# A change to a kernel

A Trainium2 kernel in raw Bass. Each change is traced through the code before it is run; then its result is given, and at the end why.

## The inputs

From the reference program:

~~~python
D_MODEL = 2048
BATCH = 1
SEQ = 128
DEPTH = 1
DEC_BATCH = 1
DEC_SEQ = 256
PAST_LEN = 128
GRID_W = 64
HEAD_DIM = 128
Q_BLOCK = 128
EPS = 1e-6
ROPE_THETA = 10000.0
DA_HEADS = 4
DA_DH = HEAD_DIM // 2
LRU_WIDTH = 512
LRU_BLOCKS = 4
LRU_BS = LRU_WIDTH // LRU_BLOCKS
LRU_C = 8.0
CONV_W = 4
CONV_LEFT = 2
NA_HEADS = 4
NA_ROWS = 8
NA_COLS = 16
GQA_Q_HEADS = 4
GQA_KV_HEADS = 2
IN_SPLITS = (DA_HEADS * HEAD_DIM, DA_HEADS * HEAD_DIM, DA_HEADS * HEAD_DIM,
             LRU_WIDTH, LRU_WIDTH,
             NA_HEADS * HEAD_DIM, NA_HEADS * HEAD_DIM, NA_HEADS * HEAD_DIM,
             GQA_Q_HEADS * HEAD_DIM, GQA_KV_HEADS * HEAD_DIM, GQA_KV_HEADS * HEAD_DIM)
IN_WIDTH = sum(IN_SPLITS)
MIX_WIDTH = DA_HEADS * HEAD_DIM + LRU_WIDTH + NA_HEADS * HEAD_DIM + GQA_Q_HEADS * HEAD_DIM
FFN_HIDDEN = ((8 * D_MODEL // 3 + 255) // 256) * 256
kernel_name = "hybrid_diffusion_parallel_heads_step"
~~~

The reference program's inputs, by name, type and shape:

~~~text
x_prompt: float32 [1, 128, 2048]
x_sample: float32 [1, 256, 2048]
cache_diff_kv: float32 [1, 1, 2, 128, 4, 128]
state_rglru: float32 [1, 1, 2, 512]
cache_na_kv: float32 [1, 1, 2, 128, 4, 128]
cache_gqa_kv: float32 [1, 1, 2, 128, 2, 128]
c: float32 [1, 2048]
c_ctx: float32 [2048]
w_mod: float32 [1, 2048, 12288]
b_mod: float32 [1, 12288]
norm_g: float32 [1, 4, 2048]
w_in: float32 [1, 2048, 5120]
diff_lambda_w: float32 [1, 4, 64]
lru_conv_w: float32 [1, 4, 512]
lru_conv_b: float32 [1, 512]
lru_gate_w: float32 [1, 2, 2, 4, 128, 128]
lru_gate_b: float32 [1, 2, 2, 512]
lru_lambda: float32 [1, 2, 512]
na_rpb: float32 [1, 4, 15, 31]
gqa_qk_g: float32 [1, 2, 128]
w_out: float32 [1, 2048, 2048]
w_ffn_in: float32 [1, 2048, 11264]
w_ffn_out: float32 [1, 5632, 2048]
~~~

## The kernel

This version passes the check below. Parts that the changes do not touch are left out, as marked.

~~~python
from contextlib import ExitStack
import numpy as np
import concourse.bass as bass
from concourse import mybir
F32 = mybir.dt.float32
F32R = mybir.dt.float32r
ALU = mybir.AluOpType
ACT = mybir.ActivationFunctionType
AX_X = mybir.AxisListType.X
P = 128
D = 2048
CTX, LAT = 128, 256
TB = (CTX + LAT) // P
T = CTX + LAT
KD = D // P
NC = 512
KG = 4
HD = 128
IN_W = 5120
IN_N = IN_W // NC
FFN = 5632
FFN_N = FFN // NC
FK = FFN // P
MOD_N = 6 * D // NC
EPS = 1e-6
LAM_INIT = 0.8 - 0.6 * 1.0
# ... lines 27 to 30 left out
RING = 2
HK = KG // 2
KH = KD // 2
KG2 = FK // KG
EARLY = 4
IN_STEPS = IN_N * KG
OUT_N = D // NC
OUT_KG = [1, 3, 0, 2]
STEPS = IN_STEPS + OUT_N * KG
# ... lines 40 to 64 left out
PLAN = tile_plan()
N_TILES = len(PLAN)
TILE = {key: t for t, key in enumerate(PLAN)}
# ... lines 68 to 73 left out
SH_M, SC_M, G_M, SH_F, SC_F, G_F = (KD * j for j in range(6))
# ... lines 75 to 90 left out
        for tb in range(TB):
# ... lines 92 to 122 left out
def build(nc, wst, xt_d, x_p, x_s, cdiff, state, cna, cgqa, c, c_ctx, b_mod, norm_g, lam_w, conv_w,
# ... lines 124 to 130 left out
    H0 = HI0 + RING * KG * NC * 4
    U0 = H0 + 2 * KD * T * 4
    P0 = U0 + FK * T * 4
    def at(name, shape, off, dt=F32):
        return nc.alloc_sbuf_tensor_at(name, shape, dt, offset=base + off)
    x_sb = at("x_sb", [P, TB, D], X0)
# ... lines 137 to 153 left out
    nabias = at("nabias", [P, 4, 2, 4, GRID_W], U0 + 12288)
    kvC = at("kvC", [P, 2, 512], U0 + 20480)
    rows_st = at("rows_st", [8, P], X0 + 15872)
    raw = at("raw", [P, RAW, KG, NC], RW0)
    whi = at("whi", [P, 2 * RING, HK * NC], HI0, F32R)
    wlo = at("wlo", [P, 2 * RAW, HK * NC], RW0, F32R)
    h_hi = at("h_hi", [P, KD, T], H0, F32R)
    h_lo = at("h_lo", [P, KD, T], H0 + KD * T * 4, F32R)
    j_hi = [at(f"j_hi{s}", [P, KG, T], H0 + s * 12288, F32R) for s in range(2)]
# ... lines 163 to 173 stand in the diff
    rows2 = at("rows2", [P, P], U0 + 57856)
    silu = at("silu", [P, 2, 2, KD], U0 + 58368)
    U = at("U", [P, IN_N, TB, NC], U0)
    pool_t = at("pool_t", [P, 768], U0 + 61440)
    gw = at("gw", [P, 4, P], U0 + 64512)
    y1 = [at(f"y1_{n}", [P, TB, NC], off) for n, off in enumerate((U0, U0 + 61440, U0 + 6144, U0 + 36864))]
    y1p = y1[0:3] + [at("y1p_3", [P, TB, NC], X0 + 16384)]
    h3T = at("h3T", [P, FK, T], U0)
    ident = at("ident", [P, P], P0)
# ... lines 183 to 187 left out
    modrow = at("modrow", [P, NC], P0 + 3072)
    diag = at("diag", [P, KG, P], P0 + 3072)
    smalls = at("smalls", [P, 184], P0 + 5120)
    sm_at = [0]
    def small(name, n):
# ... lines 193 to 199 stand in the diff
    neglam, lamt = small("neglam", 1), small("lamt", 4)
    ssA, rsA = small("ssA", 12), small("rsA", 12)
    nds, negh = small("nds", 18), small("negh", 18)
    mxt, negm, psm, prc, cfa = small("mxt", 4), small("negm", 4), small("psm", 8), small("prc", 8), small("cfa", 1)
    spt = small("spt", 32)
    NG, CW, CB, GB, LL, ST = 0, 64, 80, 84, 100, 108
    with ExitStack() as ctx:
        ps = [ctx.enter_context(nc.psum_tensor(f"ps{b}", [P, NC], F32)) for b in range(8)]
        sem = lambda name: ctx.enter_context(nc.semaphore(name))
        raw_in = [sem(f"raw_in{s}") for s in range(RAW)]
        w_hi, w_lo, w_used, m_used = sem("w_hi"), sem("w_lo"), sem("w_used"), sem("m_used")
        par_in, par2_in, x_in, tab_in = sem("par_in"), sem("par2_in"), sem("x_in"), sem("tab_in")
        xp_zero = sem("xp_zero")
        sp_a, sp_e = sem("sp_a"), sem("sp_e")
        par_t, par_cp = sem("par_t"), sem("par_cp")
        silu_t, stat_ok = sem("silu_t"), sem("stat_ok")
        sq_done, rs_done, xn_done = sem("sq_done"), sem("rs_done"), sem("xn_done")
        sq_sum, ms_ps, ms_ok, dg3_ok, rb_ps = sem("sq_sum"), sem("ms_ps"), sem("ms_ok"), sem("dg3_ok"), sem("rb_ps")
        xt_ps = sem("xt_ps")
        h_f, h_hs, h_ls = sem("h_f"), sem("h_hs"), sem("h_ls")
        stat_z, mod_row, mod_tr = sem("stat_z"), sem("mod_row"), sem("mod_tr")
        mod_col, acc_ps, part_a, part_d, u_done, y_done = (sem(n) for n in ("mod_col", "acc_ps", "part_a", "part_d", "u_done", "y_done"))
        l_setup, gw_in = sem("l_setup"), sem("gw_in")
        l_tr, l_xp, l_xc = sem("l_tr"), sem("l_xp"), sem("l_xc")
        l_gate, l_tanh, l_q, l_a, l_tq = sem("l_gate"), sem("l_tanh"), sem("l_q"), sem("l_a"), sem("l_tq")
        l_s, l_mu = sem("l_s"), sem("l_mu")
        l_g1, l_g2, l_gg, l_y = sem("l_g1"), sem("l_g2"), sem("l_gg"), sem("l_y")
        dch, pch = sem("dch"), sem("pch")
        rpb_w, bias_in, bias_ok, nd_sq = sem("rpb_w"), sem("bias_in"), sem("bias_ok"), sem("nd_sq")
        kvd_in, kva_in, kvc_in = sem("kvd_in"), sem("kva_in"), sem("kvc_in")
        lam_p, lam_e, lam_ok = sem("lam_p"), sem("lam_e"), sem("lam_ok")
        rope_ok, mb_hi, mb_lo = sem("rope_ok"), sem("mb_hi"), sem("mb_lo")
        st_t, st_cp = sem("st_t"), sem("st_cp")
        sc_ps, mx, ex, pr = sem("sc_ps"), sem("mx"), sem("ex"), sem("pr")
        t_ps, t_cp, pv_ps, o_ev = sem("t_ps"), sem("t_cp"), sem("pv_ps"), sem("o_ev")
# ... lines 235 to 241 stand in the diff
        stored = sem("stored")
        block = ctx.enter_context(nc.Block())
        def u1(tb, col, w):
            return U[:, col // NC, tb, col % NC:col % NC + w]
        def u3(col, w):
            return U[:, col // NC, :, col % NC:col % NC + w]
# ... lines 248 to 271 left out
        def used(*key):
            return 2 * GEMM_NO[TILE[key]] + 2
# ... lines 274 to 287 left out
        def _(sp):
            sp.dma_start(rows1[0:16, :], c.rearrange("a (k p) -> (a k) p", p=P)).then_inc(par_in, 16)
            sp.dma_start(rows1[16:32, :], c_ctx.rearrange("(k p) -> k p", p=P)).then_inc(par_in, 16)
            sp.dma_start(rows1[32:128, :], b_mod.rearrange("a (k p) -> (a k) p", p=P)).then_inc(par_in, 16)
            sp.dma_start(ident[:, :], ident_d).then_inc(par_in, 16)
            for t in range(N_TILES):
                if t >= RAW:
                    if t - RAW in GEMM_NO:
                        sp.wait_ge(w_used, 2 * GEMM_NO[t - RAW] + 2)
                    else:
                        sp.wait_ge(m_used, MOD_NO[t - RAW] + 1)
                if PLAN[t] in GATES_AT:
                    i = GATES_AT[PLAN[t]]
                    if i:
# ... lines 302 to 307 stand in the diff
                t = TILE[key]
                g = GEMM_NO[t]
                act.wait_ge(raw_in[t % RAW], 16 * (t // RAW + 1))
                for b in range(2):
                    if g >= RING:
                        act.wait_ge(w_used, 2 * (g - RING) + b + 1)
                    nc.scalar.activation(whi[:, 2 * (g % RING) + b], raw[:, t % RAW, HK * b:HK * b + HK].rearrange("p k n -> p (k n)"),
                                         ACT.Copy).then_inc(w_hi, 1)
            def rows_out(m):
# ... lines 317 to 319 left out
                nc.scalar.activation(modrow[:, :], ps[mod_bank(m)][:, :], ACT.Copy).then_inc(mod_row, 1)
            def acc_ready(s, tb):
                if tb < TB - 1:
                    act.wait_ge(acc_ps, 2 * ENDS[s] + tb + 1)
                else:
                    act.wait_ge(w_used, used(*step_key(s)))
            def part_out(s):
                for tb in range(TB):
                    acc_ready(s, tb)
                    nc.scalar.activation(U[:, s, tb, :], ps[in_bank(s, tb)][:, :], ACT.Copy).then_inc(part_a, 1)
            def u_out(n, tbs):
                for tb in tbs:
                    acc_ready(last_step(n), tb)
                    nc.scalar.activation(U[:, n, tb, :], ps[in_bank(last_step(n), tb)][:, :], ACT.Copy).then_inc(u_done, 1)
# ... lines 334 to 344 left out
            nc.scalar.activation(pc1[:, :], ps[4][:, 0:128], ACT.Copy).then_inc(par_cp, 1)
            act.wait_ge(par_cp, 1)
            nc.scalar.activation(silu[:, 0].rearrange("p j k -> p (j k)"), pc1[:, 0:32], ACT.Tanh,
                                 scale=0.5).then_inc(silu_t, 1)
            act.wait_ge(par_t, 2)
            nc.scalar.activation(pc2[:, 0:116], ps[5][:, 0:116], ACT.Copy).then_inc(par_cp, 1)
            act.wait_ge(sp_a, 1)
            nc.scalar.activation(spt[:, 8:16], spt[:, 0:8], ACT.Exp, scale=-1.0).then_inc(sp_e, 1)
            act.wait_ge(x_in, 16)
            for q in range(4):
                nc.scalar.activation(sq[:, KG * q:KG * q + KG, :], xT[:, KG * q:KG * q + KG, :], ACT.Square).then_inc(sq_done, 1)
            def h_high(ks, done, src):
                for k in ks:
                    act.wait_ge(h_f, done + k + 1)
                    nc.scalar.activation(h_hi[:, k, :], src[:, k, :], ACT.Copy).then_inc(h_hs, 1)
# ... lines 360 to 376 left out
            def lru_gates(i):
                for g in range(4):
                    d, kind = g % 2, g // 2
                    act.wait_ge(l_gate, i * 4 + g + 1)
                    nc.scalar.activation((RT, II)[kind][d][:, 0:LW], ps[4 + g][:, 0:LW], ACT.Tanh,
                                         bias=hb[:, i + 8 * d + 4 * kind:i + 8 * d + 4 * kind + 1],
                                         scale=0.5).then_inc(l_tanh, 1)
# ... lines 384 to 392 left out
            def norm_squares(heads, col, sl0, done):
                for a in range(TB * heads):
                    if done + a >= 6:
                        act.wait_ge(nd_sq, done + a - 5)
                    nc.scalar.activation(pool_t[:, P * ((done + a) % 6):P * ((done + a) % 6) + P], u1(a // heads, col + a % heads * HD, HD),
                                         ACT.Square, accum_out=nds[:, sl0 + a:sl0 + a + 1]).then_inc(nd_sq, 1)
            def t_out(task):
# ... lines 400 to 416 left out
                nc.scalar.activation(dst, ps[6][:, 0:w], ACT.Copy).then_inc(t_cp, 1)
            def exponent(u):
# ... lines 419 to 424 left out
                for j in range(nsoft(kind)):
                    ins = nc.scalar.activation(probs(u, j)[:, 0:w],
                                               probs(u, j)[:, 0:w] if local else ps[score_bank(u, j)][:, 0:w], ACT.Exp,
                                               bias=negm[:, 2 * (u % 2) + j:2 * (u % 2) + j + 1],
                                               scale=1.0 if local else (0.125 if kind == "A" else HD ** -0.5),
                                               accum_out=psm[:, 2 * (u % 4) + j:2 * (u % 4) + j + 1])
                ins.then_inc(ex, 1)
            def group_out(s, tb):
# ... lines 433 to 438 left out
                elif s < IN_STEPS + OUT_N:
# ... lines 440 to 446 left out
                    nc.scalar.activation(y1p[n][:, tb, :], ps[tb][:, :], ACT.Copy).then_inc(y_part, 1)
                elif s >= STEPS - OUT_N:
                    n = s % OUT_N
                    act.wait_ge(y_add, TB * (s - IN_STEPS - OUT_N) + tb + 1)
                    if n == 0 and tb == 0:
# ... lines 452 to 458 stand in the diff
                    if task[0] in ("P", "K", "Q"):
                        t_out(task)
                if s < STEPS - OUT_N:
                    group_out(s, tb)
                for what, u in GAPS[g]:
                    if what == "S":
                        exponent(u)
                for what, u in GAPS[g]:
                    if what == "V" and UNITS[u][0] == "A":
                        a = u - A0
                        act.wait_ge(o_ev, u + 1)
                        if a >= 3:
                            act.wait_ge(ss_ok, a - 2)
                        nc.scalar.activation(junk[a % 3][:, :], q_of(u), ACT.Square, accum_out=ssA[:, a:a + 1]).then_inc(ss_ok, 1)
                if g == TB * IN_STEPS - 1:
                    act.wait_ge(st_t, 1)
                    nc.scalar.activation(rows_st[0:8, :], ps[3][0:8, 0:P], ACT.Copy).then_inc(st_cp, 1)
                if g in CONV:
                    kind, h = CONV[g]
                    act.wait_ge(cv_ps, CONV_NO[kind, h] + 1)
                    nc.scalar.activation(h_hi[:, KBASE[kind] + h, :], ps[3][:, 0:T], ACT.Copy).then_inc(cv_hi, 1)
                if s >= STEPS - OUT_N:
                    group_out(s, tb)
            for s in range(STEPS):
# ... lines 483 to 502 left out
                if s == EARLY * KG:
                    act.wait_ge(lam_p, 1)
                    nc.scalar.activation(lamt[:, 2:4], lamt[:, 0:2], ACT.Exp).then_inc(lam_e, 1)
# ... lines 506 to 509 left out
                if s in (IN_STEPS - 2, IN_STEPS - 1):
                    act.wait_ge(w_used, used("in", IN_N - 1, 1))
                    for n in range(2 * (s % 2), 2 * (s % 2) + 2):
                        nc.scalar.activation(h_hi[:, 4 + n, :].rearrange("p (t f) -> p t f", f=P),
                                             u3(BX + n * P, P), ACT.Copy).then_inc(mb_hi, 1)
                if s >= EARLY * KG:
                    gap(s, 0)
                    gap(s, 1)
            def y_out(y, n, last):
                act.wait_ge(w_used, last)
# ... lines 520 to 533 stand in the diff
                if f + 1 < FK:
                    hi("up", f + 1, 0)
                act.wait_ge(w_used, used("up", f, 0))
                nc.scalar.activation(h3T[:, f, :], ps[2 * (f % 4)][:, 0:T], ACT.Tanh, scale=0.5).then_inc(s_tanh, 1)
                if f + 1 < FK:
                    hi("up", f + 1, 1)
            for n in range(4):
                for q in range(KG2):
                    hi("down", n, q)
                    v = n * KG2 + q
                    if n == 0:
                        act.wait_ge(h3_ok, KG * q + KG)
                    if v < 2:
                        act.wait_ge(w_used, used("up", FK - 1, 1))
                    else:
                        act.wait_ge(w_used, used("down", (v - 2) // KG2, (v - 2) % KG2))
# ... lines 550 to 556 stand in the diff
                g = GEMM_NO[t]
                for b in range(2):
                    pe.wait_ge(w_lo, 2 * g + b + 1)
                    yield b, whi[:, 2 * (g % RING) + b], wlo[:, 2 * (t % RAW) + b]
            def mod_tile(m, kg):
                t = TILE[("mod", m, kg)]
                if kg == 0 and m >= 2:
                    pe.wait_ge(mod_col, m if m >= 8 else m - 1)
                pe.wait_ge(raw_in[t % RAW], 16 * (t // RAW + 1))
                for kk in range(KG):
                    k = KG * kg + kk
                    ins = nc.tensor.matmul(ps[mod_bank(m)][32 * kk:32 * kk + 32, :], stat[:, 2 * k:2 * k + 32], raw[:, t % RAW, kk, :],
                                           start=(kg == 0), stop=(kg == KG - 1), tile_position=(0, 32 * kk),
                                           skip_group_check=True)
# ... lines 571 to 576 left out
            def rows_tile(key, kg, bank, xh, xl, k_last):
                for b, wh, wl in halves(TILE[key]):
                    for kk in range(HK):
                        k = KG * kg + HK * b + kk
                        cols = slice(kk * NC, (kk + 1) * NC)
                        for tb in range(TB):
                            xs = slice(tb * P, (tb + 1) * P)
                            acc = ps[bank + tb][:, :]
                            nc.tensor.matmul(acc, xh[:, kk + HK * b, xs], wh[:, cols], start=(k == 0), stop=False)
                            nc.tensor.matmul(acc, xl[:, kk + HK * b, xs], wh[:, cols], start=False, stop=False)
# ... lines 587 to 592 stand in the diff
                    if e < 0:
                        return
                    if e < EARLY:
                        pe.wait_ge(part_a, TB * e + tb + 1)
                    else:
# ... lines 598 to 605 left out
                else:
                    pe.wait_ge(y_add, TB * (s - IN_STEPS - OUT_N - 1) + tb + 1)
# ... lines 608 to 614 left out
            def step_tile(s, mid, gap):
                kg = step_key(s)[2]
                parts = list(halves(TILE[step_key(s)]))
                alone = s < EARLY * KG or s >= IN_STEPS
                first, last = alone or kg == 0, alone or kg == KG - 1
                for tb in range(TB):
                    bank_freed(s, tb)
                    xs = slice(tb * P, (tb + 1) * P)
                    acc = ps[in_bank(s, tb)][:, :]
                    for b, wh, wl in parts:
                        for kk in range(HK):
                            k = KG * kg + HK * b + kk
                            cols = slice(kk * NC, (kk + 1) * NC)
# ... lines 628 to 633 left out
                        if tb == TB - 1:
                            ins.then_inc(w_used, 1)
                        elif tb == 0 and b == 0 and mid is not None and s < EARLY * KG:
                            mod_turn(mid)
                    if last and tb < TB - 1:
                        ins.then_inc(acc_ps, 1)
                    if tb == 0 and mid is not None and s >= EARLY * KG:
                        mod_turn(mid)
# ... lines 642 to 651 stand in the diff
            nc.tensor.transpose(ps[5][:, 0:116], rows2[0:116, :], ident[0:116, 0:116]).then_inc(par_t, 1)
            pe.wait_ge(stat_ok, 1)
            pe.wait_ge(stat_z, 1)
            for kg in range(KG):
                mod_tile(0, kg)
            pe.wait_ge(sq_sum, 1)
            nc.tensor.matmul(ps[0][:, 0:T], ones[:, :], sq[:, 0, :], start=True, stop=True).then_inc(ms_ps, 1)
# ... lines 659 to 666 left out
            pe.wait_ge(xn_done, 4)
# ... lines 668 to 716 left out
            def scores(u):
# ... lines 718 to 724 left out
                for j in range(nsoft(kind)):
                    part = slice(64 * j, 64 * j + 64) if kind == "A" else slice(0, P)
# ... lines 727 to 766 left out
            def gains(idx):
# ... lines 768 to 772 left out
                elif idx < 8:
                    pe.wait_ge(y_g, 3 * (n - 1))
                else:
                    pe.wait_ge(y_g, 3 * n)
                nc.tensor.matmul(ps[gain_bank(idx)][:, :], ones[:, :], diag[:, :, :].rearrange("p f n -> p (f n)"),
                                 start=True, stop=True).then_inc(g_ps, 1)
            def gap(g):
                for what, n in GAPS[g]:
                    if what == "V":
                        values(n)
                    elif what == "P":
                        p_transposes(n)
                    elif what == "K":
                        keys_turn(n)
                    elif what == "Q":
                        queries_turn(n)
                    else:
                        scores(n)
                if g == TB * IN_STEPS - 1:
                    pe.wait_ge(l_y, 4)
                    pe.wait_ge(mod_col, 22)
                    nc.tensor.transpose(ps[3][0:8, 0:P], stc[:, :], ident[:, :]).then_inc(st_t, 1)
                if g in CONV:
                    turn_back(*CONV[g])
                if g >= TB * (STEPS - OUT_N) and g % TB < 2:
                    gains(2 * (g // TB - STEPS + OUT_N) + g % TB)
            for s in range(STEPS):
# ... lines 800 to 802 left out
                for kg in kgs:
                    mod_tile(m, kg)
                step_tile(s, m if KG - 1 in kgs else None, gap)
                i, phase = (s - EARLY * KG + 1) // 3, (s - EARLY * KG + 1) % 3
                if 0 <= i < 4 and phase == 0:
                    lru_turn(i)
# ... lines 809 to 815 stand in the diff
            def up(k, bank, w, xs, first, last):
                return nc.tensor.matmul(ps[bank][:, 0:T], w[:, k % KH * P:(k % KH + 1) * P], xs[:, k, :], start=first, stop=last)
            def up_k(k, bank, wh, wl):
                up(k, bank, wh, h_hi, k == 0, False)
                up(k, bank, wh, h_lo, False, False)
                return up(k, bank, wl, h_hi, False, k == KD - 1)
            first = [list(halves(TILE[("up", 0, part)])) for part in range(2)]
            for k in range(KD):
                pe.wait_ge(h_ls, KD + k + 1)
                for part in range(2):
                    b, wh, wl = first[part][k // KH]
                    ins = up_k(k, part, wh, wl)
                    if part == 0 and k % KH == KH - 1:
                        ins.then_inc(w_used, 1)
                if k + 5 < KD:
                    x_transpose(k + 5)
            ins.then_inc(w_used, 2)
            for f in range(1, FK):
                for part in range(2):
                    if f >= 4 and part == 0:
                        pe.wait_ge(h3_ok, f - 3)
                    for b, wh, wl in halves(TILE[("up", f, part)]):
                        for k in range(KH * b, KH * b + KH):
                            ins = up_k(k, 2 * (f % 4) + part, wh, wl)
                        ins.then_inc(w_used, 1)
            for n in range(4):
                if n >= 2:
                    pe.wait_ge(y_done, n - 1)
                for q in range(KG2):
                    v = n * KG2 + q
# ... lines 846 to 851 stand in the diff
        @block.vector
        def _(dve):
            count = [0]
            def link(ins):
                count[0] += 1
                ins.then_inc(dch, 1)
                dve.wait_ge(dch, count[0])
            V = nc.vector
            def lo(*key):
                t = TILE[key]
                g = GEMM_NO[t]
                for b in range(2):
                    dve.wait_ge(w_hi, 2 * g + b + 1)
                    V.tensor_tensor(wlo[:, 2 * (t % RAW) + b], raw[:, t % RAW, HK * b:HK * b + HK].rearrange("p k n -> p (k n)"),
                                    whi[:, 2 * (g % RING) + b].bitcast(F32), ALU.subtract).then_inc(w_lo, 1)
# ... lines 867 to 887 left out
            dve.wait_ge(sq_done, 2)
            link(V.tensor_tensor(sq[:, 0:4, :], sq[:, 0:4, :], sq[:, 4:8, :], ALU.add))
            dve.wait_ge(sq_done, 3)
            link(V.tensor_tensor(sq[:, 0:4, :], sq[:, 0:4, :], sq[:, 8:12, :], ALU.add))
            dve.wait_ge(sq_done, 4)
# ... lines 893 to 898 left out
            V.tensor_reduce(xss[:, :], dsel[:, :, :], AX_X, ALU.add).then_inc(ms_ok, 1)
            dve.wait_ge(rs_done, 1)
# ... lines 901 to 949 left out
            def part_add(s):
                n, kg = in_step(s)
# ... lines 952 to 971 left out
            def lru_decay(i):
                for d in range(2):
                    dve.wait_ge(l_tanh, i * 4 + d + 1)
                    sp = sp4[:, 4 * d + i:4 * d + i + 1]
# ... lines 976 to 1004 left out
            def row_max(u):
# ... lines 1006 to 1008 left out
                scale = 0.125 if kind == "A" else HD ** -0.5
                for j in range(nsoft(kind)):
# ... lines 1011 to 1013 left out
                    if kind == "C" and tb > 0:
                        dve.wait_ge(t_ps, probs_free(u))
                        dve.wait_ge(bias_ok, 1)
                        src, scale = probs(u, 0)[:, 0:w], 1.0
# ... lines 1018 to 1042 left out
            def group_add(s, tb):
# ... lines 1044 to 1048 left out
                else:
                    dve.wait_ge(w_used, used(*step_key(s)))
                if j == 1:
                    dve.wait_ge(y_part, TB * n + tb + 1)
                else:
                    dve.wait_ge(y_add, TB * (s - IN_STEPS - 2 * OUT_N) + tb + 1)
# ... lines 1055 to 1059 left out
            def gap(s, tb):
                g = TB * s + tb
                for what, u in GAPS[g]:
                    if what == "V":
                        evict(u)
                for what, u in GAPS[g]:
                    if what == "S":
                        row_max(u)
                group_add(s, tb)
                for what, u in GAPS.get(g - 1, []):
                    if what == "S":
                        weights_of(u)
                if g in A_SCALE:
                    h = A_SCALE[g]
                    dve.wait_ge(ra_ok, 1)
                    for a in range(TB * h, TB * h + TB):
                        o = q_of(A0 + a)
                        V.tensor_scalar(o, o, rsA[:, a:a + 1], 1.0 - LAM_INIT, ALU.mult, ALU.mult).then_inc(oa_sc, 1)
                if g in CONV:
                    kind, h = CONV[g]
                    dve.wait_ge(cv_hi, CONV_NO[kind, h] + 1)
                    k = KBASE[kind] + h
                    V.tensor_tensor(h_lo[:, k, :], ps[3][:, 0:T], h_hi[:, k, :].bitcast(F32), ALU.subtract).then_inc(cv_lo, 1)
            def diagonal(g0, n, cond, idx):
                if idx:
                    dve.wait_ge(g_ps, idx)
                for f in range(4):
                    ins = V.tensor_scalar(diag[:, f, :], ident[:, :], modc[:, g0 + 4 * n + f, cond:cond + 1], None, ALU.mult)
                ins.then_inc(dg_ok, 1)
            def y_gate(y, n, idx):
                dve.wait_ge(g_ps, idx + 2)
                for tb in range(TB):
                    dve.wait_ge(y_cp, 3 * n + tb + 1)
                    V.tensor_tensor(y[:, tb, n * NC:(n + 1) * NC], y[:, tb, n * NC:(n + 1) * NC],
                                    ps[7 if tb == 0 else 6][:, :], ALU.mult).then_inc(y_g, 1)
            def y1_gate(n, tb):
                dve.wait_ge(g_ps, 2 * n + (1 if tb == 0 else 2))
                dve.wait_ge(y_sq, TB * n + tb + 1)
                V.tensor_tensor(y1[n][:, tb, :], y1[n][:, tb, :], ps[4 + 2 * (n % 2) + (tb > 0)][:, :], ALU.mult).then_inc(y_g, 1)
            lo("in", *in_step(0))
            for s in range(STEPS):
                i, phase = (s - EARLY * KG) // 3, (s - EARLY * KG) % 3
                lru = 0 <= i < 4
                m, kgs = mod_tiles(s)
# ... lines 1104 to 1111 stand in the diff
                        y1_gate(n - 1, tb)
                if lru and phase == 0:
                    lru_conv(i)
                if KG - 1 in kgs and s < EARLY * KG:
                    mod_out(m)
# ... lines 1117 to 1130 left out
                if s in (IN_STEPS - 2, IN_STEPS - 1):
                    for b in range(2 * (s % 2), 2 * (s % 2) + 2):
                        dve.wait_ge(mb_hi, b + 1)
                        V.tensor_tensor(h_lo[:, 4 + b, :].rearrange("p (t f) -> p t f", f=P), u3(BX + b * P, P),
                                        h_hi[:, 4 + b, :].rearrange("p (t f) -> p t f", f=P).bitcast(F32),
                                        ALU.subtract).then_inc(mb_lo, 1)
                if s == IN_STEPS + 7:
                    dve.wait_ge(mod_col, 24)
                    gain(G_M, 1, False)
                    gain(SC_F, 2, True)
# ... lines 1141 to 1162 stand in the diff
                if f + 1 < FK:
                    lo("up", f + 1, 0)
                dve.wait_ge(s_tanh, f + 1)
                V.scalar_tensor_tensor(h3T[:, f, :], h3T[:, f, :], 1.0, ps[2 * (f % 4)][:, 0:T], ALU.add, ALU.mult).then_inc(s_silu, 1)
                if f + 1 < FK:
                    lo("up", f + 1, 1)
                dve.wait_ge(w_used, used("up", f, 1))
                dve.wait_ge(s_silu, f + 1)
                V.scalar_tensor_tensor(h3T[:, f, :], h3T[:, f, :], 0.5, ps[2 * (f % 4) + 1][:, 0:T], ALU.mult, ALU.mult).then_inc(h3_ok, 1)
            for n in range(4):
                for q in range(KG2):
                    v = n * KG2 + q
                    lo("down", n, q)
                    dve.wait_ge(jh, v + 1)
                    V.tensor_tensor(j_lo[v % 2][:, :, :], h3T[:, KG * q:KG * q + KG, :], j_hi[v % 2][:, :, :].bitcast(F32),
                                    ALU.subtract).then_inc(jl, 1)
                    if q == 1 and n:
# ... lines 1180 to 1191 stand in the diff
            count = [0]
            def link(ins):
                count[0] += 1
                ins.then_inc(pch, 1)
                pool.wait_ge(pch, count[0])
            G.memset(ones[:, :], 1.0)
            link(G.memset(negh[:, :], -0.5))
            def inv_rms(out, sums, n, width_):
                link(G.tensor_scalar(out, sums, 1.0 / width_, EPS, ALU.mult, ALU.add))
                return G.tensor_tensor(out, out, negh[:, 0:n], ALU.pow)
            G.memset(stat[:, 2 * KD:], 0.0).then_inc(stat_z, 1)
# ... lines 1203 to 1209 left out
            inv_rms(xrs[:, :], xss[:, :], 3, D).then_inc(rs_done, 1)
            pool.wait_ge(h_ls, KD)
            G.memset(XP[:, :], 0.0).then_inc(xp_zero, 1)
# ... lines 1213 to 1218 left out
            def halves(v, left):
                n = v.shape[-1]
                while n > left:
                    n //= 2
                    link(G.tensor_tensor(v[:, :, 0:n], v[:, :, 0:n], v[:, :, n:2 * n], ALU.add))
# ... lines 1224 to 1228 left out
            G.tensor_tensor(lamt[:, 0:2], lp[:, :, 0], lp[:, :, 1], ALU.add).then_inc(lam_p, 1)
            def norm_d(heads, col, gi, sl0, done):
                pool.wait_ge(nd_sq, done)
# ... lines 1232 to 1257 left out
            def store(dst, src):
                pool.dma_start(dst, src).then_inc(stored, 16)
                stores[0] += 16
            for n in range(4):
                pool.wait_ge(l_xp, n + 1)
                link(G.tensor_tensor(GT[:, 0:T], BGT[:, 0:T], BGT[:, 0:T], ALU.mult))
                link(G.tensor_scalar(GT[:, 0:T], GT[:, 0:T], 0.044715, 1.0, ALU.mult, ALU.add))
                G.tensor_tensor(GT[:, 0:T], GT[:, 0:T], BGT[:, 0:T], ALU.mult).then_inc(l_g1, 1)
                pool.wait_ge(l_g2, n + 1)
                link(G.tensor_scalar(GG[:, 0:T], GG[:, 0:T], 1.0, 0.5, ALU.add, ALU.mult))
# ... lines 1268 to 1273 stand in the diff
                    rope(DQ, 4, 32, 192, 320)
                    rope(DK, 2, 32, 192, 320)
                    pool.sem_inc(rope_ok, 1)
            store(o_gqa[0, 0, 0].rearrange("s h d -> s (h d)"), u1(0, DK, 256))
            store(o_gqa[0, 0, 1].rearrange("s h d -> s (h d)"), u1(0, DV, 256))
            pool.wait_ge(l_y, 4)
            pool.dma_start(kvA[:, :, :], cdiff.rearrange("b a j p h d -> p (b a j) (h d)")).then_inc(kva_in, 16)
            pool.wait_ge(u_done, TB * 2)
            rope(AQ, 8, 16, 64, 128)
            rope(AK, 8, 16, 64, 128)
            pool.sem_inc(rope_ok, 1)
# ... lines 1285 to 1293 stand in the diff
            pool.wait_ge(rpb_w, 80)
            pool.dma_start(kvC[:, :, :], cna.rearrange("b a j p h d -> p (b a j) (h d)")).then_inc(kvc_in, 16)
            for h in range(4):
                for r in range(4):
# ... lines 1298 to 1302 left out
            G.tensor_tensor(nb, nb, tables[:, 0:64].unsqueeze(1).to_broadcast([P, 32, GRID_W]), ALU.add).then_inc(bias_ok, 1)
            pool.wait_ge(u_done, TB * (IN_N - EARLY))
            store(o_na[0, 0, 0].rearrange("s h d -> s (h d)"), u1(0, CK, 512))
            store(o_na[0, 0, 1].rearrange("s h d -> s (h d)"), u1(0, CV, 512))
            pool.wait_ge(st_cp, 1)
            store(o_state.rearrange("b a d (k p) -> (b a d k) p", p=P), rows_st[0:8, :])
            pool.wait_ge(ss_ok, 12)
            link(inv_rms(rsA[:, :], ssA[:, :], 12, HD))
            pool.sem_inc(ra_ok, 1)
            pool.wait_ge(pv_ps, NU)
            pool.wait_ge(y_add, 2 * TB * OUT_N)
# ... lines 1314 to 1342 stand in the diff
        "gqa_qk_g"]
_OUTS = [(1, CTX, D), (1, LAT, D), (1, 1, 2, CTX, 4, HD), (1, 1, 2, 512), (1, 1, 2, CTX, 4, HD), (1, 1, 2, CTX, 2, HD)]
def weight_tiles(w_mod, w_in, w_out, w_ffn_in, w_ffn_out):
    def rows(w, n, kg):
        block = w[KG * P * kg:KG * P * (kg + 1), NC * n:NC * (n + 1)]
        return block.reshape(KG, P, NC).transpose(1, 0, 2).reshape(P, KG * NC)
# ... lines 1349 to 1363 left out
def shape_tables():
# ... lines 1365 to 1368 left out
    parts = [np.concatenate([mask, mask])]
# ... lines 1370 to 1395 left out
~~~

## The check

Each version is built for the chip and then run in the instruction-level simulator with its race detector on. The run must end, and the outputs must be finite and agree with the reference within bounds. A version can fail by a data race, a semaphore race, a deadlock, NaN or inf, wrong values, a read of memory that it has not written, or a refusal by the build. The simulator fills memory that was never written with NaN and refuses most reads of bytes that still belong to an earlier tile.

## Change 1, to the kernel above

~~~diff
--- before.py
+++ after.py
@@ -163,11 +163,12 @@
     j_lo = [at(f"j_lo{s}", [P, KG, T], H0 + s * 12288 + 6144, F32R) for s in range(2)]
     y2 = at("y2", [P, TB, D], H0 + KD * T * 4)
     ppad = at("ppad", [GRID_W, 4 * NA_RHO, PADW], H0 + 34816)
-    xn = at("xn", [P, 2, D], U0 + 43008)
     sq = at("sq", [P, KD, T], U0)
     xnT = at("xnT", [P, KD, T], U0 + 12288)
     ysq = at("ysq", [P, 4 * TB, NC], U0 + 12288)
-    dump = at("dump", [P, D], H0)
+    dump = at("dump", [P, 2 * TB, D // 2], H0)
+    ysd = at("ysd", [P, TB, NC], U0)
+    gate_sb = at("gate_sb", [P, 2, NC], U0 + 8192)
     dg3 = at("dg3", [P, TB, P], U0 + 2 * TB * D * 4)
     dsel = at("dsel", [P, TB, P], U0 + 2 * TB * D * 4 + 1536)
     rows1 = at("rows1", [P, P], U0 + 57344)
@@ -193,7 +194,7 @@
         sm_at[0] += n
         assert sm_at[0] <= 184
         return smalls[:, sm_at[0] - n:sm_at[0]]
-    xss, xrs = small("xss", 3), small("xrs", 3)
+    xss, xrs, xsh = small("xss", 3), small("xrs", 3), small("xsh", 6)
     yss, yrs = small("yss", 12), small("yrs", 3)
     hb, sp4 = small("hb", 16), small("sp4", 8)
     stc = small("stc", 8)
@@ -235,7 +236,8 @@
         rc_ok, ss_ok, ra_ok, oa_sc = sem("rc_ok"), sem("ss_ok"), sem("ra_ok"), sem("oa_sc")
         cv_ps, cv_hi, cv_lo = sem("cv_ps"), sem("cv_hi"), sem("cv_lo")
         dg_ok, g_ps, y_part, y_add, y_cp, y_g = (sem(n) for n in ("dg_ok", "g_ps", "y_part", "y_add", "y_cp", "y_g"))
-        y_sq, y_rs, x1_ok, x1_in = sem("y_sq"), sem("y_rs"), sem("x1_ok"), sem("x1_in")
+        y_sq, o_ps, x1_ok, x1_in = sem("y_sq"), sem("o_ps"), sem("x1_ok"), sem("x1_in")
+        out_st, gate_ok = sem("out_st"), sem("gate_ok")
         s_tanh, s_silu, h3_ok = sem("s_tanh"), sem("s_silu"), sem("h3_ok")
         jh, jl = sem("jh"), sem("jl")
         fin = sem("fin")
@@ -302,6 +304,12 @@
                         sp.wait_ge(l_gate, 4 * i)
                     sp.dma_start(gw[:, :, :], gate_w.rearrange("a d g n c e -> (a n) c (d g) e")[i]).then_inc(gw_in, 16)
                 sp.dma_start(raw[:, t % RAW].rearrange("p k n -> p (k n)"), wst[t]).then_inc(raw_in[t % RAW], 16)
+            for tb in range(TB):
+                for b in range(2):
+                    part = slice(D // 2 * b, D // 2 * (b + 1))
+                    sp.wait_ge(fin, 2 * tb + b + 1)
+                    sp.dma_start(y_p[0, :, part] if tb == 0 else y_s[0, (tb - 1) * P:tb * P, part], x_sb[:, tb, part]).then_inc(out_st, 16)
+            sp.wait_ge(out_st, 2 * TB * 16)
         @block.scalar
         def _(act):
             def hi(*key):
@@ -452,7 +460,7 @@
                         act.wait_ge(stored, 7 * 16)
                         act.wait_ge(cv_lo, 12)
                     nc.scalar.activation(ysq[:, TB * n + tb, :], y1[n][:, tb, :], ACT.Square,
-                                         accum_out=yss[:, 4 * tb + n:4 * tb + n + 1]).then_inc(y_sq, 1)
+                                         scale=D ** -0.5, accum_out=yss[:, 4 * tb + n:4 * tb + n + 1]).then_inc(y_sq, 1)
             def gap(s, tb):
                 g = TB * s + tb
                 for task in GAPS[g]:
@@ -520,14 +528,15 @@
                 for tb in range(TB):
                     b = ps[3 * (n % 2) + tb]
                     nc.scalar.activation(y[:, tb, n * NC:(n + 1) * NC], b[:, :], ACT.Copy).then_inc(y_cp, 1)
-                    ins = nc.scalar.activation(b[:, :], b[:, :], ACT.Square, accum_out=yss[:, 4 * tb + n:4 * tb + n + 1])
+                    ins = nc.scalar.activation(b[:, :], b[:, :], ACT.Square, scale=D ** -0.5,
+                                               accum_out=yss[:, 4 * tb + n:4 * tb + n + 1])
                 ins.then_inc(y_done, 1)
             gap(STEPS - 1, 2)
             for tb in range(TB):
-                act.wait_ge(x1_ok, tb + 1)
-                if tb:
-                    act.wait_ge(sq_done, 4 + tb)
-                nc.scalar.activation(dump[:, :], x_sb[:, tb, :], ACT.Square, accum_out=xss[:, tb:tb + 1]).then_inc(sq_done, 1)
+                for b in range(2):
+                    act.wait_ge(x1_ok, 2 * tb + b + 1)
+                    nc.scalar.activation(dump[:, 2 * tb + b, :], x_sb[:, tb, D // 2 * b:D // 2 * (b + 1)], ACT.Square,
+                                         scale=D ** -0.5, accum_out=xsh[:, 2 * tb + b:2 * tb + b + 1]).then_inc(sq_done, 1)
             hi("up", 0, 1)
             h_high(range(KD), KD, xnT)
             for f in range(FK):
@@ -550,7 +559,14 @@
                     nc.scalar.activation(j_hi[v % 2][:, :, :], h3T[:, KG * q:KG * q + KG, :], ACT.Copy).then_inc(jh, 1)
                     if q == 1 and n:
                         y_out(y2, n - 1, used("down", n - 1, KG2 - 1))
-            y_out(y2, 3, used("down", 3, KG2 - 1))
+            act.wait_ge(w_used, used("down", 3, 1))
+            act.wait_ge(g_ps, 16)
+            for j in range(2):
+                nc.scalar.activation(gate_sb[:, j, :], ps[7 - j][:, :], ACT.Copy).then_inc(gate_ok, 1)
+            for tb in range(TB):
+                act.wait_ge(o_ps, tb + 1)
+                nc.scalar.activation(ysd[:, tb, :], ps[3 + tb][:, :], ACT.Square, scale=D ** -0.5,
+                                     accum_out=yss[:, 4 * tb + 3:4 * tb + 4]).then_inc(y_sq, 1)
         @block.tensor
         def _(pe):
             def halves(t):
@@ -587,6 +603,19 @@
                             ins = nc.tensor.matmul(acc, xh[:, kk + HK * b, xs], wl[:, cols],
                                                    start=False, stop=(k == k_last))
                     ins.then_inc(w_used, 1)
+            def last_tile(key, kg, bank, xh, xl, k_last):
+                parts = list(halves(TILE[key]))
+                for tb in range(TB):
+                    xs = slice(tb * P, (tb + 1) * P)
+                    acc = ps[bank + tb][:, :]
+                    for b, wh, wl in parts:
+                        for kk in range(HK):
+                            k = KG * kg + HK * b + kk
+                            cols = slice(kk * NC, (kk + 1) * NC)
+                            nc.tensor.matmul(acc, xh[:, kk + HK * b, xs], wh[:, cols], start=False, stop=False)
+                            nc.tensor.matmul(acc, xl[:, kk + HK * b, xs], wh[:, cols], start=False, stop=False)
+                            ins = nc.tensor.matmul(acc, xh[:, kk + HK * b, xs], wl[:, cols], start=False, stop=(k == k_last))
+                    ins.then_inc(o_ps, 1)
             def bank_freed(s, tb):
                 if s < EARLY * KG:
                     e = s - 2
@@ -642,10 +671,10 @@
                     gap(TB * s + tb)
             def x_transpose(k):
                 b = ps[xt_bank(k)]
-                for tb in range(TB - 1):
-                    nc.tensor.transpose(b[:, tb * P:(tb + 1) * P], xn[:, tb, k * P:(k + 1) * P], ident[:, :])
-                nc.tensor.matmul(b[:, 2 * P:T], x_sb[:, 2, k * P:(k + 1) * P], diag[:, 0, :], start=True, stop=True,
-                                 skip_group_check=True).then_inc(xt_ps, 1)
+                for tb in range(TB):
+                    ins = nc.tensor.matmul(b[:, tb * P:(tb + 1) * P], x_sb[:, tb, k * P:(k + 1) * P], diag[:, tb, :],
+                                           start=True, stop=True, skip_group_check=True)
+                ins.then_inc(xt_ps, 1)
             pe.wait_ge(par_in, 64)
             nc.tensor.transpose(ps[4][:, 0:128], rows1[:, :], ident[:, :]).then_inc(par_t, 1)
             pe.wait_ge(par2_in, 96)
@@ -809,7 +838,7 @@
                 if 0 <= i < 4 and phase == 1:
                     lru_gates(i)
             pe.wait_ge(y_g, 12)
-            pe.wait_ge(x1_ok, TB)
+            pe.wait_ge(x1_ok, 2 * TB)
             pe.wait_ge(xn_done, 4 + TB)
             for k in range(5):
                 x_transpose(k)
@@ -846,6 +875,9 @@
                     pe.wait_ge(jl, v + 1)
                     if v == 0:
                         pe.wait_ge(h3_ok, FK)
+                    if v == 4 * KG2 - 1:
+                        last_tile(("down", n, q), q, 3 * (n % 2), j_hi[v % 2], j_lo[v % 2], FK - 1)
+                        break
                     rows_tile(("down", n, q), q, 3 * (n % 2), j_hi[v % 2], j_lo[v % 2], FK - 1)
                     if q in (4, 8):
                         gains(8 + 2 * n + q // 4 - 1)
@@ -1104,8 +1136,6 @@
                 n = s - (STEPS - OUT_N)
                 if s > EARLY * KG:
                     gap(s - 1, 2)
-                if n >= 0:
-                    diagonal(G_M, n, 1, 2 * n)
                 lo(*step_key(s + 1))
                 if n > 0:
                     for tb in range(TB):
@@ -1141,22 +1171,30 @@
                     gain(G_F, 3, False)
                 if s >= EARLY * KG:
                     gap(s, 1)
-            gap(STEPS - 1, 2)
+                if -1 <= n < OUT_N - 1:
+                    diagonal(G_M, n + 1, 1, 2 * n + 2)
             dve.wait_ge(x1_in, 32)
-            for tb in range(TB):
+            def residual(tb):
                 y1_gate(3, tb)
                 dve.wait_ge(y_g, 9 + tb + 1)
                 dve.wait_ge(rs_done, 2 + tb)
                 for n in range(4):
                     x = x_sb[:, tb, n * NC:n * NC + NC]
                     ins = V.scalar_tensor_tensor(x, y1[n][:, tb, :], yrs[:, tb:tb + 1], x, ALU.mult, ALU.add)
-                ins.then_inc(x1_ok, 1)
-            for tb in range(TB - 1):
-                dve.wait_ge(x1_ok, tb + 1)
+                    if n % 2:
+                        ins.then_inc(x1_ok, 1)
+            def norm_diagonal(tb):
                 dve.wait_ge(rs_done, 5 + tb)
-                V.tensor_scalar(xn[:, tb, :], x_sb[:, tb, :], xrs[:, tb:tb + 1], None, ALU.mult).then_inc(xn_done, 1)
-            dve.wait_ge(rs_done, 7)
-            V.tensor_scalar(diag[:, 0, :], ident[:, :], xrs[:, 2:3], None, ALU.mult).then_inc(xn_done, 1)
+                if tb == 0:
+                    dve.wait_ge(g_ps, 8)
+                V.tensor_scalar(diag[:, tb, :], ident[:, :], xrs[:, tb:tb + 1], None, ALU.mult).then_inc(xn_done, 1)
+            residual(0)
+            gap(STEPS - 1, 2)
+            residual(1)
+            norm_diagonal(0)
+            residual(2)
+            norm_diagonal(1)
+            norm_diagonal(2)
             lo("up", 0, 1)
             mod_and_split(range(KD), KD, SC_F, SH_F)
             for f in range(FK):
@@ -1180,12 +1218,17 @@
                         y_gate(y2, n - 1, 8 + 2 * (n - 1))
                     if q in (3, 6):
                         diagonal(G_F, n, 1 if q == 3 else 0, 8 + 2 * n + (q == 6))
-            y_gate(y2, 3, 14)
-            dve.wait_ge(y_g, 24)
-            dve.wait_ge(rs_done, 8)
+            dve.wait_ge(gate_ok, 2)
+            dve.wait_ge(y_g, 21)
             for tb in range(TB):
-                V.scalar_tensor_tensor(x_sb[:, tb, :], y2[:, tb, :], yrs[:, tb:tb + 1], x_sb[:, tb, :],
-                                       ALU.mult, ALU.add).then_inc(fin, 1)
+                dve.wait_ge(y_sq, 12 + tb + 1)
+                V.tensor_tensor(y2[:, tb, 3 * NC:], ps[3 + tb][:, :], gate_sb[:, 0 if tb == 0 else 1, :], ALU.mult).then_inc(y_g, 1)
+                dve.wait_ge(y_g, 21 + tb + 1)
+                dve.wait_ge(rs_done, 8 + tb)
+                for b in range(2):
+                    c = slice(D // 2 * b, D // 2 * (b + 1))
+                    V.scalar_tensor_tensor(x_sb[:, tb, c], y2[:, tb, c], yrs[:, tb:tb + 1], x_sb[:, tb, c],
+                                           ALU.mult, ALU.add).then_inc(fin, 1)
         @block.gpsimd
         def _(pool):
             G = nc.gpsimd
@@ -1268,6 +1311,9 @@
                 G.tensor_tensor(GG[:, 0:T], GG[:, 0:T], BGT[:, 0:T], ALU.mult).then_inc(l_gg, 1)
                 if n == 0:
                     norm_d(2, DK, 1, 12, 6)
+                    pool.wait_ge(lam_e, 1)
+                    link(G.tensor_tensor(lamt[:, 0:1], lamt[:, 3:4], lamt[:, 2:3], ALU.subtract))
+                    G.tensor_scalar(neglam[:, :], lamt[:, 0:1], 1.0, -LAM_INIT, ALU.mult, ALU.add).then_inc(lam_ok, 1)
                 if n == 1:
                     norm_d(4, DQ, 0, 0, 18)
                 if n == 2:
@@ -1285,9 +1331,6 @@
             pool.wait_ge(u_done, TB * 3)
             store(o_diff[0, 0, 0].rearrange("s h d -> s (h d)"), u1(0, AK, 512))
             store(o_diff[0, 0, 1].rearrange("s h d -> s (h d)"), u1(0, AV, 512))
-            pool.wait_ge(lam_e, 1)
-            link(G.tensor_tensor(lamt[:, 0:1], lamt[:, 3:4], lamt[:, 2:3], ALU.subtract))
-            G.tensor_scalar(neglam[:, :], lamt[:, 0:1], 1.0, -LAM_INIT, ALU.mult, ALU.add).then_inc(lam_ok, 1)
             pool.wait_ge(pv_ps, A0)
             pool.wait_ge(l_xp, 4)
             pool.wait_ge(stored, stores[0])
@@ -1314,29 +1357,32 @@
             pool.wait_ge(stored, stores[0])
             pool.dma_start(x_sb[:, 0, :], x_p.rearrange("a s d -> (a s) d")).then_inc(x1_in, 16)
             pool.dma_start(x_sb[:, 1:3, :], x_s.rearrange("a (t p) d -> p (a t) d", p=P)).then_inc(x1_in, 16)
-            def y_sums(done):
-                pool.wait_ge(y_done, done)
+            def row_means(count, done):
                 ys = yss[:, :].rearrange("p (t n) -> p t n", n=4)
-                halves(ys, 2)
+                pool.wait_ge(count, done)
                 link(G.tensor_tensor(yrs[:, :], ys[:, :, 0], ys[:, :, 1], ALU.add))
-                inv_rms(yrs[:, :], yrs[:, :], 3, D).then_inc(rs_done, 1)
-            ys = yss[:, :].rearrange("p (t n) -> p t n", n=4)
-            pool.wait_ge(y_sq, 9)
-            link(G.tensor_tensor(yrs[:, :], ys[:, :, 0], ys[:, :, 1], ALU.add))
-            link(G.tensor_tensor(yrs[:, :], yrs[:, :], ys[:, :, 2], ALU.add))
+                link(G.tensor_tensor(yrs[:, :], yrs[:, :], ys[:, :, 2], ALU.add))
+                link(G.tensor_scalar(yrs[:, :], yrs[:, :], 1.0, EPS, ALU.mult, ALU.add))
+            def row_scale(tb):
+                r = yrs[:, tb:tb + 1]
+                link(G.tensor_tensor(r, r, yss[:, 4 * tb + 3:4 * tb + 4], ALU.add))
+                G.tensor_tensor(r, r, negh[:, 0:1], ALU.pow).then_inc(rs_done, 1)
+            row_means(y_sq, 9)
             for tb in range(TB):
                 pool.wait_ge(y_sq, 9 + tb + 1)
-                r = yrs[:, tb:tb + 1]
-                link(G.tensor_tensor(r, r, ys[:, tb, 3:4], ALU.add))
-                link(G.tensor_scalar(r, r, 1.0 / D, EPS, ALU.mult, ALU.add))
+                row_scale(tb)
+            for tb in range(TB):
+                r = xrs[:, tb:tb + 1]
+                pool.wait_ge(sq_done, 4 + 2 * tb + 1)
+                link(G.tensor_scalar(r, xsh[:, 2 * tb:2 * tb + 1], 1.0, EPS, ALU.mult, ALU.add))
+                pool.wait_ge(sq_done, 4 + 2 * tb + 2)
+                link(G.tensor_tensor(r, r, xsh[:, 2 * tb + 1:2 * tb + 2], ALU.add))
                 G.tensor_tensor(r, r, negh[:, 0:1], ALU.pow).then_inc(rs_done, 1)
+            pool.wait_ge(rs_done, 7)
+            row_means(y_done, 3)
             for tb in range(TB):
-                pool.wait_ge(sq_done, 4 + tb + 1)
-                inv_rms(xrs[:, tb:tb + 1], xss[:, tb:tb + 1], 1, D).then_inc(rs_done, 1)
-            y_sums(4)
-            for tb in range(TB):
-                pool.wait_ge(fin, tb + 1)
-                store(y_p[0] if tb == 0 else y_s[0, (tb - 1) * P:tb * P, :], x_sb[:, tb, :])
+                pool.wait_ge(y_sq, 12 + tb + 1)
+                row_scale(tb)
             pool.wait_ge(stored, stores[0])
 _INS = ["x_prompt", "x_sample", "cache_diff_kv", "state_rglru", "cache_na_kv", "cache_gqa_kv", "c", "c_ctx", "b_mod",
         "norm_g", "diff_lambda_w", "lru_conv_w", "lru_conv_b", "lru_gate_w", "lru_gate_b", "lru_lambda", "na_rpb",
~~~

### Trace

1. Hunks in order.
- Layout: `xn` goes. `dump` becomes six slots of [P, 1024] at H0. `ysd` (U0) and `gate_sb` (U0+8192) are new.
- Smalls: `xsh` adds 6 columns.
- Semaphores: `y_rs` goes; `o_ps`, `out_st`, `gate_ok` are new.
- SP: six output stores after the weight stream.
- ACT: squares scaled by `D ** -0.5`; half-row squares into `dump`; a new tail copies the gates and squares banks 3 to 5.
- PE: `last_tile` increments `o_ps`; `x_transpose` multiplies by three diagonals; the `x1_ok` wait becomes 6.
- DVE: the G_M diagonal with cond 1 moves to the end of the preceding step; `residual` and `norm_diagonal` are interleaved; the tail goes by tb and half.
- Pool: the lambda block moves to LRU turn 0; the row means are rewritten; the stores leave.

2. Space in smalls. 3+3+6=12, yss+yrs 15 → 27, hb+sp4 24 → 51, stc 8 → 59, neglam+lamt 5 → 64, ssA+rsA 24 → 88, nds+negh 36 → 124, mxt to cfa 25 → 149, spt 32 → 181. The assert allows 184. `dump` is 6·4096 = 24576 bytes, exactly the bytes of `h_hi`.

3. Can `dump` overwrite `h_hi` while PE reads it? DVE now runs `residual(0)` before `gap(STEPS - 1, 2)`, so x1_ok may be 1 with the last tb still in PE. ACT, however, still runs its own `gap(STEPS - 1, 2)` first. Its `group_out` waits y_add 3·11+3 = 36, which DVE raises only after `w_used` of the last step. PE has finished with h_hi by then. The removed `sq_done` waits guarded repeated writes of one dump; the six slots are now disjoint. The later `h_high` writes wait h_f, behind xt_ps, xn_done 7, rs_done 7 and sq_done 10, so they follow every dump write.

4. Does `residual(0)` deadlock ahead of the last gap? It needs x1_in 32; Pool issues those loads after pv_ps NU and y_add 24, which is j=1 and j=2 only. The attention outputs feed projection steps, so they precede the last gap. It needs g_ps 7, from gains(6) at PE gap (STEPS-1, 0), and y_sq 10, which follows y_add 34 from DVE gap (STEPS-1, 0). It needs rs_done 2, and Pool gets there after y_sq 10. None depends on DVE gap 2.

5. Counts of the residual phase. x1_ok rises at n=1 and n=3: 2, 4, 6. ACT waits 2tb+b+1, reading columns 0..1023 after n=1. sq_done goes 4 → 10; Pool waits 5,6, then 7,8, then 9,10. rs_done: 1, then 2..4 from yrs, 5..7 from xrs. `norm_diagonal(0)` waits 5, which needs Pool past y_sq 12; DVE gap 2 already ran, so ACT reaches 12. For `norm_diagonal(1)`, x1_ok 4 was raised by residual(1). No cycle.

6. Diagonals. At n=-1, s = IN_STEPS+11, `diag` is written over `modrow`. DVE passed `mod_col` 24 at IN_STEPS+7 and all MOD_N = 24 chunks have left modrow. At n=0,1,2 the waits are g_ps 2,4,6, the same as the old start-of-step waits one step on. gains(2n+1) runs at PE gap (s,1) and needs the cond 0 diagonal, whose line is left out. PE cannot finish the step before that gap, so the passing code must issue it before DVE group_add (s,2). The new wait comes after DVE gap (s,1). Could a cond 0 issue sit between the new place and group_add (s,2)? Lines 1055-1059 are left out, but the old `gap(s - 1, 2)` leaves only its own earlier lines, and those printed contain no diagonal. `n` could be rebound in omitted lines 1117-1130; nothing printed shows that.

7. `norm_diagonal(0)` waits g_ps 8 before overwriting diag; tb 1 and 2 follow in DVE order. `x_transpose` computes x.T @ diag(rs) for each tb in separate 128-column slices, each with start=True. By the Trainium skill's PSUM page a `first_mm` clears bits, not data; no slice accumulates later, so the slices survive. The result equals the old xn transpose. PE waits xn_done 7 and y_g 12 first.

8. Scaling. (x·D^-0.5)² summed is the mean. Pool adds EPS once: in `row_means` before the fourth quarter, and on the first half for xrs. All yss writers carry the scale. The initial xss path keeps its own 1/D. The arithmetic agrees.

9. Lambda. Pool waits lam_e in turn 0. lam_p is raised earlier on Pool, and ACT issues the Exp at s=16 needing only that; ACT's printed waits there need nothing that Pool does after turn 0. The overwrite of lamt[0] follows lam_e. It closes.

10. Last tile: n=3, q=10, v=43. `last_tile` waits both w_lo halves and finishes banks 3, 4, 5 in turn, o_ps 1, 2, 3. It gives no w_used, so who needs it? The old ACT y_out wait is gone, the SP waits concern t-RAW, and the j buffers wait v-2. Nobody printed. start=False is right at q=10.

11. Tail aliases. `ysd` and `gate_sb` lie within U0..12288, which is h3T f 0..7, q 0 and 1. The last readers are ACT j_hi and DVE j_lo at n=3, q≤1. ACT waits `used("down", 3, 1)`; PE got there after jl, so both reads are over. g_ps 16 matches gains(14) and (15), in banks 7 and 6 as y_gate read them. gate_sb[0]=bank 7 for tb 0, [1]=bank 6 otherwise.

12. Tail order. Is there an ACT and DVE meeting on bank 3+tb? DVE waits y_sq 13+tb, raised by the ACT square of that bank, while PE is in a later bank. That satisfies the PSUM page's one-engine-per-bank rule. y_g is 12+9 = 21, then 22..24. Pool: y_done 3 comes from n=0..2, then y_sq 13..15, rs_done 8..10. `pool.wait_ge(rs_done, 7)` covers the previous pow before yrs is rewritten. Residual's reads of yrs lie before x1_ok 6, which ACT passed long before y_done.

13. Stores. fin rises 1..6 by tb and half; SP waits 2tb+b+1 and sends the same half. All six add to out_st and only the total 96 is awaited, so partial completions cannot mislead. The old y_s indexing is kept.

14. The riskiest new access is `dump` over `h_hi`, with DVE residual(0) moved ahead; ACT's own `gap(STEPS - 1, 2)` and its y_add 36 wait close it. Next is the h3T overlay, closed by `used("down", 3, 1)`. No printed line leads to a fault, so a pass is forecast, with some doubt from the omitted DVE lines.

Verdict before the run: it passes the check (chance of passing: 86 in 100).

### Result

The version passed the check. It also gave the right result on a Trainium2 chip.

## Why change 1 passed

A near version failed with a data race:

~~~text
PsumBankConflict: PSUM bank conflict (core 0): Activation READ(ps3) and the earlier DVE READ(ps3) both use PSUM bank 3, partitions 0-31, and nothing orders them: the earlier instruction is DVE instruction #1209 and engine Activation is only synchronized with DVE instructions through #1208.
Prior Instruction I-15152 : DVE TensorTensor wait:S[o_ps]>=1 out=[dt.float32@y2_91_set+1536:[[6144, 128], [1, 512]]] in=[dt.float32@ps3_set:[[512, 128], [1, 512]], dt.float32@gate_sb_98_set:[[1024, 128], [1, 512]]] op=AluOpType.mult  update:S[y_g]++1
[cut]
~~~

From that version to this one:

~~~diff
--- before.py
+++ after.py
@@ -1222,5 +1222,5 @@
             dve.wait_ge(y_g, 21)
             for tb in range(TB):
-                dve.wait_ge(o_ps, tb + 1)
+                dve.wait_ge(y_sq, 12 + tb + 1)
                 V.tensor_tensor(y2[:, tb, 3 * NC:], ps[3 + tb][:, :], gate_sb[:, 0 if tb == 0 else 1, :], ALU.mult).then_inc(y_g, 1)
                 dve.wait_ge(y_g, 21 + tb + 1)
~~~

The place most likely to break is the tail, where two engines read the accumulator banks of `last_tile`. ACT squares `ps[3 + tb]` into `ysd` after `act.wait_ge(o_ps, tb + 1)`, and DVE multiplies the same bank by `gate_sb`.

What keeps them apart is `dve.wait_ge(y_sq, 12 + tb + 1)`. The ACT square of that bank raises `y_sq` to 13, 14, 15, so DVE reads only after ACT has finished. PE raises `o_ps` after its last matmul in the bank and then works in a later bank or has ended.

The near version had `dve.wait_ge(o_ps, tb + 1)` there. Both readers then started on the same PE increment, with no edge between them. Its message names that pair: the DVE TensorTensor with `wait:S[o_ps]>=1`, writing `y2` from `ps3` and `gate_sb`, against an Activation READ of `ps3`, likely the tb 0 square, since the cut text does not print it.

The deciding rule is in the message and in the Trainium skill's PSUM page: two engines must not access one bank and quadrant at once, and reads against reads count. That page measured the ScalarE and VectorE read pair as a collision on the chip. The near version has no chip run.

The trace in hindsight. Step 12 decided it: it asks whether ACT and DVE meet on bank 3+tb and closes this with `y_sq` 13+tb, the exact edge the near version lacked. Step 14 ranks `dump` over `h_hi` as the riskiest access and leaves this pair out.



Step 6 rested on left-out lines (the cond 0 diagonal, a possible rebinding of `n`). Steps 9 and 10 relied on printed waits only ("Nobody printed"). The pass settles those doubts for the simulator's check, and the right result on the chip agrees with it.

To carry over. When a tail is reworked so that ACT and DVE both read one PSUM bank after the same PE increment, check for a wait that orders the two readers against each other, since read against read in one bank and quadrant also conflicts.
